# A change to a kernel

A Trainium2 kernel in raw Bass. Each change is traced through the code before it is run; then its result is given, and at the end why.

## The inputs

From the reference program:

~~~python
D_MODEL = 1024
BATCH = 1
SEQ = 256
DEPTH = 2
N_MEM = 256
BRANCH_WIDTH = 512
N_BRANCH = 3
MLA_HEADS = 8
MLA_NOPE = 64
MLA_ROPE = 32
MLA_QK = MLA_NOPE + MLA_ROPE
MLA_V = BRANCH_WIDTH // MLA_HEADS
Q_RANK = 384
KV_RANK = 256
ROPE_THETA = 10000.0
Q_BLOCK = 128
SG_CHUNK = 128
SG_GROUPS = 4
SG_WIDTH = BRANCH_WIDTH
X_HEADS = 4
X_HEAD_DIM = BRANCH_WIDTH // X_HEADS
D_FF = 2688
N_EXPERTS = 8
TOP_K = 2
D_FF_EXPERT = 3584
N_DENSE = (DEPTH + 1) // 2
N_MOE = DEPTH // 2
EPS = 1e-6
P_DQ = Q_RANK
P_DKV = KV_RANK
P_KR = MLA_ROPE
P_SG = 2 * SG_WIDTH
P_XQ = X_HEADS * X_HEAD_DIM
P_GATE = N_BRANCH * D_MODEL
P_TOTAL = P_DQ + P_DKV + P_KR + P_SG + P_XQ + P_GATE
SPLITS = [P_DQ, P_DQ + P_DKV, P_DQ + P_DKV + P_KR, P_DQ + P_DKV + P_KR + P_SG,
          P_DQ + P_DKV + P_KR + P_SG + P_XQ]
kernel_name = 'hybrid_mla_sgmlp_mem_moe_encoder'
~~~

The reference program's inputs, by name, type and shape:

~~~text
x: float32 [1, 256, 1024]
mem: float32 [1, 256, 1024]
positions: int32 [1, 256]
g_mix: float32 [2, 1024]
w_in: float32 [2, 1024, 5280]
g_q: float32 [2, 384]
g_kv: float32 [2, 256]
w_uq: float32 [2, 384, 768]
w_uk: float32 [2, 256, 512]
w_uv: float32 [2, 256, 512]
g_sg: float32 [2, 512]
w_s: float32 [2, 4, 128, 128]
b_s: float32 [2, 4, 128]
g_mem: float32 [1024]
w_mkv: float32 [2, 1024, 1024]
w_br: float32 [2, 3, 512, 1024]
b_gate: float32 [2, 3, 1024]
w_out: float32 [2, 1024, 1024]
g_ffn: float32 [2, 1024]
dense_w1: float32 [1, 1024, 2688]
dense_w3: float32 [1, 1024, 2688]
dense_w2: float32 [1, 2688, 1024]
w_router: float32 [1, 1024, 8]
moe_w1: float32 [1, 8, 1024, 3584]
moe_w3: float32 [1, 8, 1024, 3584]
moe_w2: float32 [1, 8, 3584, 1024]
g_final: float32 [1024]
~~~

## The kernel

This version passes the check below. Parts that the changes do not touch are left out, as marked.

~~~python
from contextlib import ExitStack
import numpy as np
import concourse.bass as bass
from concourse import mybir
F32 = mybir.dt.float32
F32R = mybir.dt.float32r
I32 = mybir.dt.int32
U32 = mybir.dt.uint32
ALU = mybir.AluOpType
ACT = mybir.ActivationFunctionType
AX_X = mybir.AxisListType.X
P = 128
CAP = 128
# ... lines 14 to 19 stand in the diff
EPS = 1e-6
TWO_PI = 6.283185307179586
# ... lines 22 to 24 left out
def plan_psum(depth, heads, x_heads, fcd, nblk):
    groups, used, turn = {}, [0] * 8, [0]
    def take(name, bank=None, among=(0, 1, 2, 3, 6, 7)):
        if bank is None:
            bank = among[turn[0] % len(among)]
# ... lines 30 to 39 stand in the diff
            take(("mv", l, t))
        for n in range(4):
            take(("nT", 3 * l + 1, n))
        for name in ("cq", "ckv", "sv", "su", "qx"):
            for t in range(2):
                take((name, l, t))
# ... lines 46 to 55 stand in the diff
            if step[0] != "O":
                take((step[0], l) + step[1:])
# ... lines 58 to 99 left out
def mixer_steps(heads, x_heads):
    steps = []
    fill = [(n, d) for n in (1, 2) for d in range(8)]
# ... lines 103 to 122 left out
def build(nc, x, mem, positions, g_mix, w_in, g_q, g_kv, w_uq, w_uk, w_uv, g_sg, w_s, b_s, g_mem,
          w_mkv, w_br, b_gate, w_out, g_ffn, dense_w1, dense_w3, dense_w2, w_router, moe_w1, moe_w3,
          moe_w2, g_final, out):
    DEPTH, D, PT = w_in.shape
    SEQ = x.shape[1]
    QR, KVR = g_q.shape[1], g_kv.shape[1]
    SG = g_sg.shape[1]
    G = w_s.shape[1]
    NBR, BW = w_br.shape[1], w_br.shape[2]
    NOPE, ROPE, H, XH = 64, 32, 8, 4
    QK = NOPE + ROPE
    FD, FE, NE = dense_w1.shape[2], moe_w1.shape[3], moe_w1.shape[1]
    T, KD = SEQ // P, D // P
    KB = BW // P
    FCD, FCM = FD // P, FE // P
    BD, BM = 2, 4
    ND, NM = -(-FCD // BD), FCM // BM
# ... lines 140 to 144 left out
    JOBS = NE * (-(-SEQ // CAP))
# ... lines 146 to 148 left out
    with ExitStack() as ctx:
        def sb(name, shape, dt=F32):
            return ctx.enter_context(nc.sbuf_tensor(name, shape, dt))
        def sem(name):
            return ctx.enter_context(nc.semaphore(name))
# ... lines 154 to 160 left out
        hn = sb("hn", [P, T, D])
        hT = [sb(f"hT_{i}", [P, KD, SEQ], F32R) for i in ("hi", "lo")]
        mT = [sb(f"mT_{i}", [P, KD, SEQ], F32R) for i in ("hi", "lo")]
        yT = [sb(f"yT_{i}", [P, 2, KB, SEQ], F32R) for i in ("hi", "lo")]
        cqkv = sb("cqkv", [P, T, QR + KVR + ROPE])
        cT = sb("cT", [P, 5, SEQ])
        sgv = sb("sgv", [P, T * SG])
        qxT = sb("qxT", [P, XH, SEQ])
        mkT = sb("mkT", [P, XH, SEQ])
        mv = sb("mv", [P, T, BW])
        pbuf = sb("pbuf", [P, T * D])
        ident = sb("ident", [P, P])
        lower = sb("lower", [P, P])
# ... lines 174 to 181 stand in the diff
        pos_f = sb("pos_f", [P, T])
        cos_t = sb("cos_t", [P, T, ROPE // 2])
        sin_t = sb("sin_t", [P, T, ROPE // 2])
        sumsq = sb("sumsq", [P, 12])
        rin = sb("rin", [P, 10])
# ... lines 187 to 193 left out
        wrt = sb("wrt", [P, KD, NE])
# ... lines 195 to 209 left out
        v_sb = scratch[:, 3072:3072 + T * BW].rearrange("p (t c) -> p t c", t=T)
# ... lines 211 to 220 left out
        sv = sgv[:, :].rearrange("p (t c) -> p t c", t=T)
        bs_row = hn[:, 0, 0:G * P]
        ws_raw = hn[:, 1, 0:G * P].rearrange("p (g j) -> p g j", g=G)
        wsT = hn[:, 1, G * P:].rearrange("p (g j) -> p g j", g=G)
        sig = cT[:, 0:2, :]
        ang = qxT[:, 0, 0:4 * T * ROPE // 2].rearrange("p (n t r) -> p n t r", n=4, t=T)
# ... lines 227 to 232 stand in the diff
        silu_m = junk.rearrange("p (n s) -> p n s", n=2)
# ... lines 234 to 248 stand in the diff
        ws_in = sem("ws_in")
        row_in = sem("row_in")
        pos_in = sem("pos_in")
        router_in = sem("router_in")
        gf_in = sem("gf_in")
        stored = sem("stored")
        raw_in = [sem(f"raw_in{i}") for i in range(RAW)]
        hi_ready = sem("hi_ready")
        lo_ready = sem("lo_ready")
        pool_step = sem("pool_step")
        consts = sem("consts")
# ... lines 260 to 268 left out
        vn_ready = sem("vn_ready")
# ... lines 270 to 276 left out
        silu_ready = sem("silu_ready")
        gap_ready = sem("gap_ready")
# ... lines 279 to 284 stand in the diff
        y_final = sem("y_final")
        def rows(w, c0, c1, r0=0, r1=None):
            r1 = w.shape[0] if r1 is None else r1
            return w[r0:r1, c0:c1].rearrange("(k p) c -> p k c", p=P)
        pieces, nth_piece = [], {}
        turn = 0
        def piece(key, slots, *parts, split=True, slot=None):
            nonlocal turn
            n_split = sum(1 for p in pieces if p[3] is not None)
            if slot is None:
                slot = turn % slots
                turn += 1
            nth_piece[key] = len(pieces)
            pieces.append((key, slot, parts, n_split if split else None))
        for l in range(DEPTH):
# ... lines 300 to 327 left out
            if l % 2 == 0:
                j = l // 2
                for b in range(ND + 1):
                    if b < ND:
                        z = min((b + 1) * BD * P, FD)
                        for name, w in (("w1", dense_w1), ("w3", dense_w3)):
                            piece((name, l, b), RAW, rows(w[j], b * BD * P, z))
                    if b:
# ... lines 336 to 341 stand in the diff
            if b:
                e_pieces += [("w2", b - 1, 0), ("w2", b - 1, 1)]
        e_pieces += [("w2", NM - 1, 0), ("w2", NM - 1, 1)]
# ... lines 345 to 351 stand in the diff
        def floats(n):
            return sum(src.shape[1] * src.shape[2] for src in pieces[n][2])
# ... lines 354 to 357 left out
        def full(eng, name, j=0):
            reached(eng, name, j)
            return banks[groups[name].bank]
        def read(eng, name, j=0):
            g = groups[name]
            eng.wait_ge(bank_free[g.bank], g.use + g.per * j)
        def free(ins, name):
            ins.then_inc(bank_free[groups[name].bank], 1)
# ... lines 366 to 373 left out
        def room(name, after=0):
            limit = marks[name][0] + after
            for m, n in enumerate(split_order):
                key, slot = pieces[n][:2]
                old = [("piece",) + pieces[split_order[m - SPLIT]][0]] if m >= SPLIT else []
                for q in range(n - 1, -1, -1):
                    if pieces[q][1] == slot:
                        if pieces[q][3] is None:
                            old.append(pieces[q][0])
                        break
                if slot >= MIX_RAW:
                    old.append(("o", key[1], T - 1))
                if any(marks[o][0] >= limit for o in old):
                    return m
# ... lines 388 to 407 stand in the diff
                           allow_small_or_imprecise_dtypes=True).then_inc(consts, 1)
            nc.gpsimd.iota(iota_e[:, :], pattern=[[1, NE]], base=0, channel_multiplier=0,
                           allow_small_or_imprecise_dtypes=True).then_inc(consts, 1)
            nc.gpsimd.memset(rank[:, :, :], -1.0).then_inc(consts, 1)
            nc.gpsimd.memset(comb[:, :, :], 0.0).then_inc(consts, 1)
        N_CONST = 6
        @block.tensor
        def _(pe):
            count, recording = 0, True
            def mark(ins, *names):
                nonlocal count
                count += 1
                ins.then_inc(products, 1)
                if recording:
                    for name in names:
                        marks[name] = [count, 0]
            def claim(name, j=0):
                g = groups[name]
                if g.use > 1:
                    pe.wait_ge(bank_free[g.bank], g.use - 1 + g.per * j)
                return banks[g.bank]
            def acc(bank, lhs, rhs, n):
                for k in range(n):
                    ins = nc.tensor.matmul(bank, lhs(k), rhs(k), start=(k == 0), stop=(k == n - 1))
                return ins
# ... lines 433 to 440 left out
            def weight(key, k):
                n = nth_piece[key]
                m = pieces[n][3]
                pe.wait_ge(lo_ready, m + 1)
                size = floats(n)
                return [w[:, m % SPLIT, 0:size].rearrange("p (k c) -> p k c", k=k) for w in (whi, wlo)]
            def raw_weight(key):
                n = nth_piece[key]
                raw_wait(pe, n)
                return raw[:, pieces[n][1], :]
# ... lines 451 to 459 stand in the diff
                    for t in range(T):
                        a = c * SEQ + t * P
                        ins = nc.tensor.transpose(b[:, a:a + P], src[:, t, tok(2 * n + c)], ident[:, :])
# ... lines 463 to 474 left out
            for l in range(DEPTH):
# ... lines 476 to 492 left out
                def transposed(name, src, norm=None):
                    for n in range(2):
                        w = weight((name, l, n), KD)
                        b = claim((name, l, n))
                        for c in range(2):
                            ins = acc3(b[:, c * SEQ:(c + 1) * SEQ], lambda a, k: w[a][:, k, tok(c)],
                                       lambda a, k: src[a][:, k, :], range(KD), True, True,
                                       None if n or c else norm)
# ... lines 501 to 506 stand in the diff
                token_major("cq", hT, 3 * l + 1)
                token_major("ckv", hT)
                token_major("sv", hT)
# ... lines 510 to 515 left out
                mark(ins, ("wsT", l))
                for t in range(T):
                    read(pe, ("ckv", l, t))
# ... lines 519 to 524 stand in the diff
                    w = raw_weight(("uq", l, n))[:, 0:3 * 384].rearrange("p (k c) -> p k c", k=3)
                    for t in range(T):
                        b = claim(("q", l, t, n))
# ... lines 528 to 530 left out
                for i, name in enumerate(("k", "v")):
                    for t in range(T):
# ... lines 533 to 545 stand in the diff
                    b = claim(name)
                    ins = acc3(b[:, 0:SEQ], lambda a, k: wg[a][:, k, tok(d % 2)], lambda a, k: hT[a][:, k, :],
                               range(KD), True, True)
# ... lines 549 to 561 left out
                for step in steps:
# ... lines 563 to 597 left out
                    elif kind in ("qT", "kT"):
# ... lines 599 to 601 left out
                        src = q_sb if kind == "qT" else k_sb
# ... lines 603 to 635 left out
                for n in range(2):
                    for k in range(2):
                        if n == 0:
                            pe.wait_ge(merged, KD * l + KD // 2 * (k + 1))
# ... lines 640 to 651 left out
                if l % 2 == 0:
                    def up(b_):
                        w1, w3 = weight(("w1", l, b_), KD), weight(("w3", l, b_), KD)
                        last = min(BD, FCD - b_ * BD) - 1
# ... lines 656 to 667 left out
                    def down(b_):
                        m = min(BD, FCD - b_ * BD)
                        w2 = weight(("w2", l, b_), m)
# ... lines 671 to 689 left out
            pe.wait_ge(router_in, 16)
# ... lines 691 to 699 left out
            pe.wait_ge(consts, N_CONST)
# ... lines 701 to 705 left out
            nc.tensor.matmul(b[:, 2 * NE:3 * NE], ones[:, :], mask[:, 0, :], start=True, stop=False)
            ins = nc.tensor.matmul(b[:, 2 * NE:3 * NE], ones[:, :], mask[:, 1, :], start=False, stop=True)
            mark(ins, ("rank", l))
# ... lines 709 to 716 stand in the diff
            def job(j):
                def e_weight(kind, b_, half):
                    i = e_at[kind, b_, half]
                    pe.wait_ge(lo_ready, E0 + i + 1 + PER_E * j)
# ... lines 721 to 735 left out
                def down(b_):
                    read(pe, ("eT", b_), j)
                    for half in range(2):
                        w = e_weight("w2", b_, half)
                        for n in range(2):
                            if b_ == 0 and half == 0:
                                claim(("ey", n), j)
                            last = b_ == NM - 1 and half == 1
# ... lines 744 to 751 left out
                for b_ in range(NM):
# ... lines 753 to 755 left out
                    up("w3", "e3", b_)
# ... lines 757 to 763 stand in the diff
                pe.wait_ge(sel_ready, j + 2)
# ... lines 765 to 768 left out
                read(pe, ("selT", 0), j)
                for n in range(2):
# ... lines 771 to 778 stand in the diff
                job(j)
# ... lines 780 to 788 left out
        def _(sp):
            last_in = {}
            def wait_slot(slot, scratch):
                if slot in last_in:
                    old = pieces[last_in[slot]]
                    if old[3] is None:
                        reached(sp, old[0])
                    else:
# ... lines 797 to 803 stand in the diff
                wait_slot(slot, key[1] if slot >= MIX_RAW and n_split is not None else None)
                offset = 0
                for src in parts:
                    chunks, width = src.shape[1], src.shape[2]
                    dst = raw[:, slot, offset:offset + chunks * width].rearrange("p (k c) -> p k c", k=chunks)
# ... lines 809 to 857 stand in the diff
                nonlocal n_hi
                for m in range(n_hi, m_end):
                    n = split_order[m]
                    raw_wait(act, n)
                    if m >= SPLIT:
                        reached(act, ("piece",) + pieces[split_order[m - SPLIT]][0])
                    nc.scalar.activation(whi[:, m % SPLIT, 0:floats(n)], raw[:, pieces[n][1], 0:floats(n)],
                                         ACT.Copy).then_inc(hi_ready, 1)
                n_hi = max(n_hi, m_end)
# ... lines 867 to 877 left out
            def norm_hi(i, dst, gain):
                for n in range(4):
                    b = full(act, ("nT", i, n))
                    for c in range(2):
                        k = 2 * n + c
                        ins = nc.scalar.activation(dst[0][:, k, :], b[:, c * SEQ:(c + 1) * SEQ], ACT.Copy,
                                                   scale=cols[:, gain + k:gain + k + 1])
                    ins.then_inc(hT_hi, 1)
# ... lines 886 to 898 stand in the diff
                        if l:
# ... lines 900 to 954 left out
                def unit_tanh(n, d):
# ... lines 956 to 962 left out
                    nc.scalar.activation(sig[:, u % 2, :], b[:, 0:SEQ], ACT.Tanh, scale=0.5,
                                         bias=half_gate[:, c:c + 1]).then_inc(tanh_ready, 1)
                own_squares()
                for step in steps:
# ... lines 967 to 987 left out
                    elif kind == "mo":
                        b = full(act, name)
                        nc.scalar.activation(yT[0][:, 1, step[1], :], b[:, 0:SEQ], ACT.Copy).then_inc(y_hi, 1)
# ... lines 991 to 997 left out
                for n in range(2):
                    hi_parts(room(("oT", l, n)))
                    b = full(act, ("oT", l, n))
                    nc.scalar.activation(yT[0][:, 0, 2 * n:2 * n + 2, :].rearrange("p h s -> p (h s)"), b[:, :],
                                         ACT.Copy).then_inc(y_hi, 1)
# ... lines 1003 to 1012 left out
                hi_parts(room(("out", l, 1, 1), 1))
# ... lines 1014 to 1020 stand in the diff
                            norm_hi(3 * l + 3, mT, c_of["mem"])
                        hi_parts(room(("up", l, c)))
# ... lines 1023 to 1028 stand in the diff
            def rows_T(name, n, j):
                b = full(act, name, j)
                for c in range(4):
                    ins = nc.scalar.activation(hselT[0][:, n, c * CAP:(c + 1) * CAP], b[:, c * CAP:(c + 1) * CAP],
                                               ACT.Copy, scale=cols[:, gain + 4 * n + c:gain + 4 * n + c + 1])
                ins.then_inc(rows_hi, 1)
# ... lines 1035 to 1041 stand in the diff
                        act.wait_ge(raw_in[i % RAW], 16 * (PER_E // RAW) * j + (e_base[i % RAW] + 16 * (i // RAW + 1)))
                        reached(act, ("e_piece",) + e_pieces[i - SPLIT], j if i >= SPLIT else j - 1)
                        nc.scalar.activation(whi[:, (E0 + i) % SPLIT, :], raw[:, i % RAW, :],
                                             ACT.Copy).then_inc(hi_ready, 1)
                    n_hi = max(n_hi, i_end)
                def hidden_hi(b_):
                    hi_parts(job_room(("eT", b_)))
                    b = full(act, ("eT", b_), j)
                    nc.scalar.activation(gated_m[0][:, b_ % 2, :], b[:, :], ACT.Copy).then_inc(g_hi, 1)
                for b_ in range(NM):
# ... lines 1052 to 1060 left out
                    else:
                        hi_parts(job_room(("selT", 0)))
# ... lines 1063 to 1075 stand in the diff
            overflow = act.value_load(more[0:1, 0:1], min_val=0, max_val=1)
            with act.If(overflow > 0):
# ... lines 1078 to 1083 left out
        def _(dve):
# ... lines 1085 to 1106 left out
            n_lo = 0
            def lo_parts(m_end):
                nonlocal n_lo
                for m in range(n_lo, m_end):
                    n = split_order[m]
                    size = floats(n)
                    dve.wait_ge(hi_ready, m + 1)
                    V.tensor_tensor(wlo[:, m % SPLIT, 0:size], raw[:, pieces[n][1], 0:size],
                                    whi[:, m % SPLIT, 0:size].bitcast(F32), ALU.subtract).then_inc(lo_ready, 1)
                n_lo = max(n_lo, m_end)
            def normalise(i, t):
                row_scale(i, t)
                V.tensor_scalar(hn[:, t, :], x_sb[:, t, :], rin[:, 6 + t:7 + t], None, ALU.mult).then_inc(hn_ready, 1)
            def normalise_memory():
                for t in range(T):
                    V.tensor_scalar(hn[:, t, :], hn[:, t, :], rin[:, 8 + t:9 + t], None, ALU.mult).then_inc(hn_ready, 1)
            def norm_lo(i, dst, gain):
                for n in range(4):
                    b = full(dve, ("nT", i, n))
                    dve.wait_ge(hT_hi, 4 * i + n + 1)
                    for c in range(2):
                        k = 2 * n + c
                        ins = V.scalar_tensor_tensor(out=dst[1][:, k, :], in0=b[:, c * SEQ:(c + 1) * SEQ],
# ... lines 1130 to 1146 stand in the diff
            for t in range(T):
                link(V.tensor_scalar(ang[:, 0, t, :], inv_freq[:, :], pos_f[:, t:t + 1], None, ALU.mult))
# ... lines 1149 to 1167 left out
            for l in range(DEPTH):
# ... lines 1169 to 1195 left out
                V.tensor_copy(nr[:, 0, 0:4], rin[:, 0:4]).then_inc(lat_inv, 1)
# ... lines 1197 to 1200 left out
                for t in range(T):
                    V.tensor_scalar(sv[:, t, :], sv[:, t, :], rin[:, 4 + t:5 + t], None,
                                    ALU.mult).then_inc(vn_ready, 1)
# ... lines 1204 to 1209 left out
                for n in range(3):
                    lo_parts(room(("cT", l, n)))
                    b = full(dve, ("cT", l, n))
                    for c in range(2 if n < 2 else 1):
                        k = 2 * n + c
# ... lines 1215 to 1224 stand in the diff
                for t in range(T):
                    lo_parts(room(("sg", l, t)))
# ... lines 1227 to 1233 left out
                for t in range(T):
                    read(dve, ("sg", l, t))
                    u = uT[:, :, t * P:(t + 1) * P]
# ... lines 1237 to 1242 stand in the diff
                    for t in range(T):
                        shape = [P, heads, h2]
# ... lines 1245 to 1259 left out
                def unit_merge(n, d):
# ... lines 1261 to 1273 left out
                    if n == 0:
                        link(V.tensor_copy(mT[0][:, d, :], mixT[:, d, :]))
                        V.tensor_tensor(mT[1][:, d, :], mixT[:, d, :], mT[0][:, d, :].bitcast(F32),
                                        ALU.subtract).then_inc(merged, 1)
                for step in steps:
# ... lines 1279 to 1282 left out
                    if kind in ("ms", "as"):
# ... lines 1284 to 1288 left out
                        V.tensor_scalar(nmax[:, nth % 2, :], rmax[:, nth % 2, :], -(XS if kind == "ms" else QS), None,
                                        ALU.mult).then_inc(max_ready, 1)
# ... lines 1291 to 1330 left out
                for n in range(2):
# ... lines 1332 to 1334 left out
                    part = [v[:, 0, 2 * n:2 * n + 2, :].rearrange("p h s -> p (h s)") for v in yT]
# ... lines 1336 to 1349 left out
                lo_parts(room(("out", l, 1, 1), 1))
                norm_lo(3 * l + 2, hT, c_of["ffn"] + l * KD)
# ... lines 1352 to 1358 stand in the diff
                            norm_lo(3 * l + 3, mT, c_of["mem"])
                        lo_parts(room(("up", l, c)))
                        dve.wait_ge(silu_ready, c + 1)
                        b = banks[groups["up", l, c].bank]
                        g = g32_d[:, c % 2, :]
                        part = [v[:, c // BD % 2, c % BD, :] for v in gated_d]
# ... lines 1365 to 1370 stand in the diff
            read(dve, ("logits", l))
            for t in range(T):
# ... lines 1373 to 1375 left out
            V.tensor_tensor(gap[:, 0, :], top_v[:, :, 1], top_v[:, :, 0], ALU.subtract).then_inc(gap_ready, 1)
            dve.wait_ge(consts, N_CONST)
# ... lines 1378 to 1403 left out
            V.tensor_scalar(more[:, :], most[:, 0:1], float(CAP), None, ALU.is_gt).then_inc(flag_ready, 1)
# ... lines 1405 to 1409 left out
            def rows_T(name, n, j, nth):
                b = full(dve, name, j)
                dve.wait_ge(rows_hi, nth)
                for c in range(4):
                    part = [v[:, n, c * CAP:(c + 1) * CAP] for v in hselT]
# ... lines 1415 to 1420 left out
            select(0)
# ... lines 1422 to 1428 stand in the diff
                        s = (E0 + i) % SPLIT
                        dve.wait_ge(hi_ready, PER_E * j + (E0 + i + 1))
                        V.tensor_tensor(wlo[:, s, :], raw[:, i % RAW, :], whi[:, s, :].bitcast(F32),
                                        ALU.subtract).then_inc(lo_ready, 1)
                    n_lo = max(n_lo, i_end)
                def hidden_lo(b_):
                    lo_parts(job_room(("eT", b_)))
                    b = full(dve, ("eT", b_), j)
                    dve.wait_ge(g_hi, NM * j + (b_ + 1))
                    free(V.tensor_tensor(gated_m[1][:, b_ % 2, :], b[:, :], gated_m[0][:, b_ % 2, :].bitcast(F32),
                                         ALU.subtract), ("eT", b_))
                for b_ in range(NM):
# ... lines 1441 to 1447 left out
                    if b_ == 1:
                        full(dve, ("selT", 0), j)
                        V.tensor_copy(cur[:, 0, :], rank[:, :, bass.ds(j + 1, 1)].rearrange("p t o -> p (t o)")).then_inc(cur_ready, 1)
# ... lines 1451 to 1463 stand in the diff
                        read(dve, name, j - 1)
                        b = full(dve, name, j)
# ... lines 1466 to 1471 stand in the diff
            overflow = dve.value_load(more[0:1, 0:1], min_val=0, max_val=1)
# ... lines 1473 to 1476 left out
            for t in range(T):
                row_scale(-1, t)
                V.scalar_tensor_tensor(out=hn[:, t, :], in0=x_sb[:, t, :], scalar=rin[:, 6 + t:7 + t], in1=gf_row,
                                       op0=ALU.mult, op1=ALU.mult).then_inc(y_final, 1)
# ... lines 1481 to 1495 left out
~~~

## The check

Each version is built for the chip and then run in the instruction-level simulator with its race detector on. The run must end, and the outputs must be finite and agree with the reference within bounds. A version can fail by a data race, a semaphore race, a deadlock, NaN or inf, wrong values, a read of memory that it has not written, or a refusal by the build. The simulator fills memory that was never written with NaN and refuses most reads of bytes that still belong to an earlier tile. The race detector takes semaphore waits and drains, with what follows from them, as order. Queue order serves between TensorE's matmuls and transposes, except in the row-tile case below; on another engine it does not order a compute instruction's write after an earlier compute instruction's read, whatever the distance. It also counts as data races, when nothing orders them, two engines on one PSUM bank and 32-partition quadrant, reads included; two matmuls from different row tiles of one tiling mode into one bank and quadrant; and two Pool instructions in which different Q7 cores both read or both write the same 16 partitions, the cores being counted from each operand's start partition. A wait on an engine's compute instruction covers its earlier compute instructions. Most reads of SBUF or PSUM bytes last written under another tensor's name are refused, padding included.

## Change 1, to the kernel above

~~~diff
--- before.py
+++ after.py
@@ -14,6 +14,7 @@
 RAW = 7
 MIX_RAW = 3
 SPLIT = 3
+EARLY = 1
 MEM_AT = 6
 SLOT = 2048
 HALF = 512
@@ -30,10 +31,11 @@
             turn[0] += 1
         used[bank] += 1
         groups[name] = Group(bank, used[bank])
+    take("mem_gain")
+    for n in range(4):
+        take(("nT", 0, n))
     take("vecs")
     for l in range(depth):
-        for n in range(4 if l == 0 else 0):
-            take(("nT", 3 * l, n))
         for n in range(2):
             take(("mk", l, n))
         for t in range(2):
@@ -46,10 +48,12 @@
         take(("wsT", l))
         for n in range(3):
             take(("cT", l, n))
+        for t in range(2):
+            take(("sg", l, t))
         for n in range(2):
             for t in range(2):
                 take(("q", l, t, n))
-        for name in ("k", "v", "sg"):
+        for name in ("k", "v"):
             for t in range(2):
                 take((name, l, t))
         for step in mixer_steps(heads, x_heads):
@@ -174,8 +178,8 @@
         ones = sb("ones", [P, P])
         iota_cap = sb("iota_cap", [P, CAP])
         iota_e = sb("iota_e", [P, NE])
-        n_vec = 2 * DEPTH * KD + KD + DEPTH * (3 + 2 + G) + DEPTH * NBR * KD
-        cols = sb("cols", [P, n_vec])
+        n_vec = 2 * DEPTH * KD + DEPTH * (3 + 2 + G) + DEPTH * NBR * KD
+        cols = sb("cols", [P, n_vec + KD])
         half_gate = sb("half_gate", [P, DEPTH * NBR * KD])
         inv_freq = sb("inv_freq", [P, ROPE // 2])
         pos_i = sb("pos_i", [P, T], I32)
@@ -227,6 +231,7 @@
         kr = cT[:, 2, 0:T * ROPE].rearrange("p (t o d) -> p t o d", t=T, o=1)
         gated_tmp = sgv[:, 0:2 * SEQ].rearrange("p (n s) -> p n s", n=2)
         vec_rows = sgv[0:n_vec, 0:P]
+        gain_rows = cqkv[0:KD, 0, 0:P]
         silu_d = junk.rearrange("p (n s) -> p n s", n=4)
         g32_d = pT_flat[:, 0:2 * SEQ].rearrange("p (n s) -> p n s", n=2)
         gated_d = [v[:, :, 0:BD, :] for v in yT]
@@ -234,15 +239,19 @@
         g32_m = pT_flat.rearrange("p (n s) -> p n s", n=2)
         gated_m = [v[:, :, 0:2, :].rearrange("p n a s -> p n (a s)") for v in yT]
         hselT = [v[:, :, 2:4, :].rearrange("p n a s -> p n (a s)") for v in yT]
-        y_sb = qxT[:, :, :].rearrange("p k s -> p (k s)")
-        sel = sgv[:, 0:T * CAP].rearrange("p (t s) -> p t s", t=T)
-        selT = sgv[:, T * CAP:2 * T * CAP].rearrange("p (t s) -> p t s", t=T)
+        hT_flat = [v[:, :, :].rearrange("p k s -> p (k s)") for v in hT]
+        y_part = [v[:, 0:D] for v in hT_flat]
+        sel = hT_flat[0][:, D:D + T * CAP].rearrange("p (t s) -> p t s", t=T)
+        selT = hT_flat[0][:, D + T * CAP:D + 2 * T * CAP].rearrange("p (t s) -> p t s", t=T)
+        hn_part = [v[:, :, :].rearrange("p k s -> p (k s)").rearrange("p (t c) -> p t c", t=T) for v in mT]
         gf_row = mkT[:, :, :].rearrange("p k s -> p (k s)")
         at, c_of = 0, {}
-        for name, n in (("mix", DEPTH * KD), ("ffn", DEPTH * KD), ("mem", KD), ("q", DEPTH * 3),
+        for name, n in (("mix", DEPTH * KD), ("ffn", DEPTH * KD), ("q", DEPTH * 3),
                         ("kv", DEPTH * 2), ("sg", DEPTH * G), ("gate", DEPTH * NBR * KD)):
             c_of[name] = at
             at += n
+        c_of["mem"] = n_vec
+        gain_in = sem("gain_in")
         vecs_in = sem("vecs_in")
         x_in = sem("x_in")
         mem_in = sem("mem_in")
@@ -279,6 +288,9 @@
         gap_exp = sem("gap_exp")
         mask_ready = sem("mask_ready")
         flag_ready = sem("flag_ready")
+        ey_hi = sem("ey_hi")
+        hn_hi = sem("hn_hi")
+        hn_lo = sem("hn_lo")
         y_hi = sem("y_hi")
         cur_ready = sem("cur_ready")
         sel_ready = sem("sel_ready")
@@ -336,6 +348,14 @@
                         piece(("w2", l, b - 1), RAW,
                               rows(dense_w2[j], 0, D, (b - 1) * BD * P, min(b * BD * P, FD)))
         E0 = sum(1 for p in pieces if p[3] is not None)
+        def e_source(kind, b, half, e, shift=0):
+            if kind == "w2":
+                r0 = (b * BM + half * BM // 2) * P
+                src = moe_w2[0, shift:, :, :][e, r0:r0 + BM // 2 * P, :]
+            else:
+                w = moe_w1 if kind == "w1" else moe_w3
+                src = w[0, shift:, :, :][e, half * D // 2:(half + 1) * D // 2, b * BM * P:(b + 1) * BM * P]
+            return src.rearrange("(k p) c -> p k c", p=P)
         e_pieces = []
         for b in range(NM):
             e_pieces += [("w1", b, 0), ("w1", b, 1), ("w3", b, 0), ("w3", b, 1)]
@@ -345,7 +365,9 @@
         PER_E = len(e_pieces)
         assert PER_E % RAW == 0 and PER_E % SPLIT == 0
         e_at = {key: i for i, key in enumerate(e_pieces)}
-        e_base = [16 * sum(len(p[2]) for p in pieces if p[1] == s) for s in range(RAW)]
+        for i in range(EARLY):
+            piece(("e", i), RAW, e_source(*e_pieces[i], 0))
+        e_base = [16 * sum(len(p[2]) for p in pieces if p[1] == s and p[0][0] != "e") for s in range(RAW)]
         def raw_wait(eng, n):
             s = pieces[n][1]
             eng.wait_ge(raw_in[s], 16 * sum(len(p[2]) for p in pieces[:n + 1] if p[1] == s))
@@ -388,20 +410,30 @@
             return len(split_order)
         def job_room(name, after=0):
             limit = marks[name][0] + after
-            return sum(1 for i in range(PER_E)
+            return sum(1 for i in range(PER_E + EARLY)
                        if i < SPLIT or marks[("e_piece",) + e_pieces[i - SPLIT]][0] < limit)
         block = ctx.enter_context(nc.Block())
         @block.gpsimd
         def _(pool):
-            n = 0
-            for tile, value in ((ident, 0.0), (lower, 1.0), (ones, 1.0)):
-                nc.gpsimd.memset(tile[:, :], value).then_inc(pool_step, 1)
+            nc.gpsimd.memset(ident[:, :], 0.0).then_inc(pool_step, 1)
+            pool.wait_ge(pool_step, 1)
+            nc.gpsimd.affine_select(out=ident[:, :], in_=ident[:, :], compare_op=ALU.not_equal, fill=1.0,
+                                    base=0, pattern=[[-1, P]], channel_multiplier=1).then_inc(consts, 1)
+            for name, v in (("mix", g_mix), ("ffn", g_ffn), ("q", g_q), ("kv", g_kv), ("sg", g_sg)):
+                n = v.shape[0] * v.shape[1] // P
+                pool.dma_start(vec_rows[c_of[name]:c_of[name] + n, :],
+                               v.rearrange("l (k p) -> (l k) p", p=P)).then_inc(vecs_in, 16)
+            pool.dma_start(vec_rows[c_of["gate"]:n_vec, :],
+                           b_gate.rearrange("l n (k p) -> (l n k) p", p=P)).then_inc(vecs_in, 16)
+            pool.dma_start(pos_i[:, :], positions[0].rearrange("(t p) -> p t", p=P),
+                           allow_slow_non_contiguous=True).then_inc(pos_in, 16)
+            pool.dma_start(wrt[:, :, :], w_router[0].rearrange("(k p) e -> p k e", p=P)).then_inc(router_in, 16)
+            for tile in (lower, ones):
+                nc.gpsimd.memset(tile[:, :], 1.0).then_inc(pool_step, 1)
             for i in range(ROPE // 2):
                 f = np.float32(1.0) / np.power(np.float32(10000.0), np.float32(2 * i) / np.float32(ROPE))
                 nc.gpsimd.memset(inv_freq[:, i:i + 1], float(f)).then_inc(pool_step, 1)
             pool.wait_ge(pool_step, 3)
-            nc.gpsimd.affine_select(out=ident[:, :], in_=ident[:, :], compare_op=ALU.not_equal, fill=1.0,
-                                    base=0, pattern=[[-1, P]], channel_multiplier=1).then_inc(consts, 1)
             nc.gpsimd.affine_select(out=lower[:, :], in_=lower[:, :], compare_op=ALU.is_gt, fill=0.0,
                                     base=0, pattern=[[1, P]], channel_multiplier=-1).then_inc(consts, 1)
             nc.gpsimd.iota(iota_cap[:, :], pattern=[[1, CAP]], base=0, channel_multiplier=0,
@@ -451,9 +483,9 @@
             def tok(t):
                 return slice(t * P, (t + 1) * P)
             pe.wait_ge(consts, 1)
-            pe.wait_ge(vecs_in, 16 * 7)
-            b = claim("vecs")
-            mark(nc.tensor.transpose(b[:, 0:n_vec], vec_rows, ident[0:n_vec, 0:n_vec]), "vecs")
+            pe.wait_ge(gain_in, 16)
+            b = claim("mem_gain")
+            mark(nc.tensor.transpose(b[:, 0:KD], gain_rows, ident[0:KD, 0:KD]), "mem_gain")
             def transpose_rows(name, src, n):
                 b = claim(name)
                 for c in range(min(2, src.shape[2] // P - 2 * n)):
@@ -501,6 +533,9 @@
                         mark(ins, (name, l, n), ("piece", name, l, n))
                 if l == 0:
                     transpose_norm(0)
+                    pe.wait_ge(vecs_in, 16 * 6)
+                    b = claim("vecs")
+                    mark(nc.tensor.transpose(b[:, 0:n_vec], vec_rows, ident[0:n_vec, 0:n_vec]), "vecs")
                 transposed("mk", mT, 3 * l)
                 token_major("mv", mT)
                 transpose_norm(3 * l + 1)
@@ -519,6 +554,13 @@
                     read(pe, ("cq", l, t))
                 for n in range(3):
                     transpose_rows(("cT", l, n), cqkv[:, :, 0:QR + KVR], n)
+                pe.wait_ge(vn_ready, T * (l + 1))
+                read(pe, ("wsT", l))
+                for t in range(T):
+                    b = claim(("sg", l, t))
+                    for g in range(G):
+                        ins = nc.tensor.matmul(b[:, tok(g)], sv[:, t, tok(g)], wsT[:, g, :], start=True, stop=True)
+                    mark(ins, ("sg", l, t))
                 for n in range(3):
                     read(pe, ("cT", l, n))
                 for n in range(2):
@@ -533,13 +575,6 @@
                         b = claim((name, l, t))
                         ins = acc(b[:, :], lambda k: cT[:, 3 + k, tok(t)], lambda k: w[:, 2 * i + k, :], 2)
                         mark(ins, (name, l, t), *([("ukv", l)] if i and t else []))
-                pe.wait_ge(vn_ready, T * (l + 1))
-                read(pe, ("wsT", l))
-                for t in range(T):
-                    b = claim(("sg", l, t))
-                    for g in range(G):
-                        ins = nc.tensor.matmul(b[:, tok(g)], sv[:, t, tok(g)], wsT[:, g, :], start=True, stop=True)
-                    mark(ins, ("sg", l, t))
                 def unit(n, d):
                     name = ("unit", l, n, d)
                     wg = weight(("gate", l, n, d // 2), KD)
@@ -709,8 +744,12 @@
             def gather(name, n, j):
                 b = claim(name, j)
                 for c in range(4):
-                    ins = acc(b[:, c * CAP:(c + 1) * CAP], lambda t: hn[:, t, tok(4 * n + c)], lambda t: sel[:, t, :], T)
+                    for t in range(T):
+                        for a in range(2):
+                            ins = nc.tensor.matmul(b[:, c * CAP:(c + 1) * CAP], hn_part[a][:, t, tok(4 * n + c)],
+                                                   sel[:, t, :], start=(t + a == 0), stop=(t + a == T))
                 mark(ins, name)
+            pe.wait_ge(hn_lo, T)
             pe.wait_ge(sel_ready, 1)
             for n in range(2):
                 gather(("gather0", l, n), n, 0)
@@ -757,7 +796,7 @@
                     if b_ == 0:
                         b = claim(("selT", 0), j)
                         for t in range(T):
-                            ins = nc.tensor.transpose(b[:, tok(t)], sel[:, t, :], ident[:, :])
+                            ins = nc.tensor.transpose(b[:, tok(t)], sel[:, t, :].bitcast(F32), ident[:, :])
                         mark(ins, ("selT", 0))
                     if b_:
                         down(b_ - 1)
@@ -771,8 +810,9 @@
                     read(pe, ("ey", n), j)
                     for t in range(T):
                         b = claim(("scatter", 2 * n + t), j)
-                        ins = nc.tensor.matmul(b[:, :], selT[:, t, :], y_sb[:, n * HALF:(n + 1) * HALF],
-                                               start=True, stop=True)
+                        for a in range(2):
+                            ins = nc.tensor.matmul(b[:, :], selT[:, t, :], y_part[a][:, n * HALF:(n + 1) * HALF],
+                                                   start=(a == 0), stop=(a == 1))
                         mark(ins, ("scatter", 2 * n + t))
             before, names = count, set(marks)
             with pe.Fori(0, NE) as j:
@@ -797,7 +837,8 @@
                         sp.wait_ge(lo_ready, old[3] + 1)
                 if scratch is not None:
                     read(sp, ("o", scratch, T - 1))
-            sp.dma_start(hn[:, :, :], mem[0].rearrange("(t p) c -> p t c", p=P)).then_inc(mem_in, 16)
+            for t in range(T):
+                sp.dma_start(hn[:, t, :], mem[0, t * P:(t + 1) * P, :]).then_inc(mem_in, 16)
             for n, (key, slot, parts, n_split) in enumerate(pieces):
                 if n == MIX_RAW:
                     sp.dma_start(x_sb[:, :, :], x[0].rearrange("(t p) c -> p t c", p=P)).then_inc(x_in, 16)
@@ -809,49 +850,36 @@
                     sp.dma_start(dst, src).then_inc(raw_in[slot], 16)
                     offset += chunks * width
                 last_in[slot] = n
-            def job_loads(j, e, first_job):
-                for i, (kind, b, half) in enumerate(e_pieces):
+            def job_loads(j, e, last):
+                if not last:
+                    sp.snap(e * (D * FE) * 4)
+                for i in range(EARLY, PER_E + EARLY):
                     slot = i % RAW
-                    if first_job and i < RAW:
-                        wait_slot(slot, DEPTH - 1 if slot >= MIX_RAW else None)
+                    sp.wait_ge(lo_ready, E0 + i - RAW + 1 + PER_E * j)
+                    if i < PER_E:
+                        src = e_source(*e_pieces[i], e)
                     else:
-                        sp.wait_ge(lo_ready, E0 + i - RAW + 1 + PER_E * j)
-                    if kind == "w2":
-                        r0 = (b * BM + half * BM // 2) * P
-                        src = moe_w2[0, e, r0:r0 + BM // 2 * P, :]
-                    else:
-                        src = (moe_w1 if kind == "w1" else moe_w3)[0, e, half * D // 2:(half + 1) * D // 2,
-                                                                  b * BM * P:(b + 1) * BM * P]
-                    src = src.rearrange("(k p) c -> p k c", p=P)
+                        src = e_source(*e_pieces[i - PER_E], 0 if last else e, 0 if last else 1)
                     dst = raw[:, slot, :].rearrange("p (k c) -> p k c", k=src.shape[1])
                     sp.dma_start(dst, src).then_inc(raw_in[slot], 16)
-            job_loads(0, 0, True)
-            with sp.Fori(1, NE) as e:
+            with sp.Fori(0, NE - 1) as e:
                 job_loads(e, e, False)
+            job_loads(NE - 1, NE - 1, True)
             read(sp, ("nT", 3 * DEPTH - 1, 3))
             sp.dma_start(gf_row, g_final.partition_broadcast(P)).then_inc(gf_in, 16)
             sp.wait_ge(flag_ready, 1)
             overflow = sp.value_load(more[0:1, 0:1], min_val=0, max_val=1)
             with sp.If(overflow > 0):
-                with sp.Fori(0, JOBS - NE) as e:
+                with sp.Fori(0, NE - 1) as e:
                     job_loads(e + NE, e, False)
+                job_loads(JOBS - 1, NE - 1, True)
             for t in range(T):
                 sp.wait_ge(y_final, t + 1)
                 sp.dma_start(out[0, t * P:(t + 1) * P, :], hn[:, t, :]).then_inc(stored, 16)
             sp.wait_ge(stored, 16 * T)
         @block.scalar
         def _(act):
-            act.dma_start(vec_rows[c_of["mem"]:c_of["mem"] + KD, :],
-                          g_mem.rearrange("(k p) -> k p", p=P)).then_inc(vecs_in, 16)
-            for name, v in (("mix", g_mix), ("ffn", g_ffn), ("q", g_q), ("kv", g_kv), ("sg", g_sg)):
-                n = v.shape[0] * v.shape[1] // P
-                act.dma_start(vec_rows[c_of[name]:c_of[name] + n, :],
-                              v.rearrange("l (k p) -> (l k) p", p=P)).then_inc(vecs_in, 16)
-            act.dma_start(vec_rows[c_of["gate"]:n_vec, :],
-                          b_gate.rearrange("l n (k p) -> (l n k) p", p=P)).then_inc(vecs_in, 16)
-            act.dma_start(pos_i[:, :], positions[0].rearrange("(t p) -> p t", p=P),
-                          allow_slow_non_contiguous=True).then_inc(pos_in, 16)
-            act.dma_start(wrt[:, :, :], w_router[0].rearrange("(k p) e -> p k e", p=P)).then_inc(router_in, 16)
+            act.dma_start(gain_rows, g_mem.rearrange("(k p) -> k p", p=P)).then_inc(gain_in, 16)
             n_sq = 0
             n_hi = 0
             def hi_parts(m_end):
@@ -886,13 +914,14 @@
             n_unit = 0
             for l in range(DEPTH):
                 if l == 0:
-                    act.wait_ge(mem_in, 16)
                     for t in range(T):
+                        act.wait_ge(mem_in, 16 * (t + 1))
                         square(hn[:, t, :], D, 10 + t)
-                    read(act, "vecs")
+                    read(act, "mem_gain")
                     hi_parts(2)
                     norm_hi(0, mT, c_of["mem"])
                     hi_parts(SPLIT)
+                    read(act, "vecs")
                     act.wait_ge(x_in, 16)
                 for n in range(2):
                     for t in range(T):
@@ -1014,7 +1043,8 @@
                 norm_hi(3 * l + 2, hT, c_of["ffn"] + l * KD)
                 own_squares()
                 if l % 2 == 0:
-                    act.dma_start(hn[:, :, :], mem[0].rearrange("(t p) c -> p t c", p=P)).then_inc(mem_in, 16)
+                    for t in range(T):
+                        act.dma_start(hn[:, t, :], mem[0, t * P:(t + 1) * P, :]).then_inc(mem_in, 16)
                     for c in range(FCD):
                         if c == MEM_AT:
                             hi_parts(room(("nT", 3 * l + 3, 0)))
@@ -1023,6 +1053,8 @@
                         b = full(act, ("up", l, c))
                         nc.scalar.activation(silu_d[:, c % 4, :], b[:, 0:SEQ], ACT.Silu).then_inc(silu_ready, 1)
                     hi_parts(room(("y", l, 3), 1))
+            for t in range(T):
+                nc.scalar.activation(hn_part[0][:, t, :], hn[:, t, :], ACT.Copy).then_inc(hn_hi, 1)
             act.wait_ge(gap_ready, 1)
             nc.scalar.activation(gap[:, 1, :], gap[:, 0, :], ACT.Exp).then_inc(gap_exp, 1)
             gain = c_of["ffn"] + (DEPTH - 1) * KD
@@ -1035,7 +1067,7 @@
             for n in range(2):
                 rows_T(("gather0", DEPTH - 1, n), n, 0)
             def expert(j):
-                n_hi = 0
+                n_hi = EARLY
                 def hi_parts(i_end):
                     nonlocal n_hi
                     for i in range(n_hi, i_end):
@@ -1063,13 +1095,14 @@
                         b = full(act, ("selT", 0), j)
                         free(nc.scalar.activation(selT.rearrange("p t s -> p (t s)"), b[:, 0:T * P],
                                                   ACT.Copy), ("selT", 0))
-                for n in range(2):
-                    hi_parts(job_room(("gather", n)))
+                hidden_hi(NM - 1)
+                for n in range(2):
                     rows_T(("gather", n), n, j)
-                hidden_hi(NM - 1)
-                hi_parts(PER_E)
-                b = full(act, ("ey", 0), j)
-                free(nc.scalar.activation(y_sb[:, 0:HALF], b[:, :], ACT.Copy), ("ey", 0))
+                hi_parts(job_room(("ey", 0)))
+                for n in range(2):
+                    b = full(act, ("ey", n), j)
+                    nc.scalar.activation(y_part[0][:, n * HALF:(n + 1) * HALF], b[:, :], ACT.Copy).then_inc(ey_hi, 1)
+                hi_parts(PER_E + EARLY)
             with act.Fori(0, NE) as j:
                 expert(j)
             act.wait_ge(flag_ready, 1)
@@ -1130,17 +1163,20 @@
                                                      scalar=cols[:, gain + k:gain + k + 1],
                                                      in1=dst[0][:, k, :].bitcast(F32), op0=ALU.mult, op1=ALU.subtract)
                     free(ins, ("nT", i, n))
-            b = full(dve, "vecs")
-            V.tensor_copy(cols[:, :], b[:, 0:n_vec])
-            free(V.tensor_scalar(half_gate[:, :], b[:, c_of["gate"]:n_vec], 0.5, None, ALU.mult), "vecs")
-            read(dve, "vecs")
+            b = full(dve, "mem_gain")
+            free(V.tensor_copy(cols[:, n_vec:], b[:, 0:KD]), "mem_gain")
+            read(dve, "mem_gain")
             dve.wait_ge(squares, N_SQ[0])
             means(8, 10, sumsq[:, 10:12], D)
             inv_sqrt(8, 10)
             normalise_memory()
             lo_parts(2)
             norm_lo(0, mT, c_of["mem"])
+            b = full(dve, "vecs")
+            V.tensor_copy(cols[:, 0:n_vec], b[:, 0:n_vec])
+            free(V.tensor_scalar(half_gate[:, :], b[:, c_of["gate"]:n_vec], 0.5, None, ALU.mult), "vecs")
             lo_parts(SPLIT)
+            read(dve, "vecs")
             dve.wait_ge(pos_in, 16)
             dve.wait_ge(pool_step, 3 + ROPE // 2)
             link(V.tensor_copy(pos_f[:, :], pos_i[:, :]))
@@ -1215,10 +1251,6 @@
                         g = c_of["q"] + l * 3 + k if k < 3 else c_of["kv"] + l * 2 + k - 3
                         ins = V.tensor_scalar(cT[:, k, :], b[:, c * SEQ:(c + 1) * SEQ], cols[:, g:g + 1], None, ALU.mult)
                     free(ins, ("cT", l, n))
-                for t in range(T):
-                    lo_parts(room(("v", l, t)))
-                    b = full(dve, ("v", l, t))
-                    free(V.tensor_scalar(v_sb[:, t, :], b[:, :], rin[:, 2 + t:3 + t], None, ALU.mult), ("v", l, t))
                 dve.wait_ge(row_in, 16 * (l + 1))
                 for n in range(2):
                     read(dve, ("su", l, n))
@@ -1237,6 +1269,10 @@
                     link(V.tensor_tensor(u, u, mixed[:, t, :].rearrange("p (g i) -> p g i", g=G), ALU.mult))
                 link(V.tensor_copy(yT[0][:, 0, :, :], uT))
                 V.tensor_tensor(yT[1][:, 0, :, :], uT, yT[0][:, 0, :, :].bitcast(F32), ALU.subtract).then_inc(yb_ready, 1)
+                for t in range(T):
+                    lo_parts(room(("v", l, t)))
+                    b = full(dve, ("v", l, t))
+                    free(V.tensor_scalar(v_sb[:, t, :], b[:, :], rin[:, 2 + t:3 + t], None, ALU.mult), ("v", l, t))
                 def rotate(dst, src, heads, ready):
                     h2 = ROPE // 2
                     tmp = sgv[:, :].rearrange("p (n t h r) -> p n t h r", n=4, t=T, h=H)[:, :, :, 0:heads, :]
@@ -1352,7 +1388,7 @@
                 if l % 2 == 0:
                     for c in range(FCD):
                         if c == MEM_AT - 2:
-                            dve.wait_ge(mem_in, 32)
+                            dve.wait_ge(mem_in, 16 * 2 * T)
                             normalise_memory()
                         if c == MEM_AT:
                             lo_parts(room(("nT", 3 * l + 3, 0)))
@@ -1365,6 +1401,10 @@
                         link(V.tensor_tensor(g, silu_d[:, c % 4, :], b[:, SEQ:2 * SEQ], ALU.mult))
                         link(V.tensor_copy(part[0], g))
                         free(V.tensor_tensor(part[1], g, part[0].bitcast(F32), ALU.subtract), ("up", l, c))
+            for t in range(T):
+                dve.wait_ge(hn_hi, t + 1)
+                V.tensor_tensor(hn_part[1][:, t, :], hn[:, t, :], hn_part[0][:, t, :].bitcast(F32),
+                                ALU.subtract).then_inc(hn_lo, 1)
             l = DEPTH - 1
             b = full(dve, ("logits", l))
             free(V.tensor_copy(logits[:, :, :].rearrange("p t e -> p (t e)"), b[:, 0:T * NE]), ("logits", l))
@@ -1422,7 +1462,7 @@
             for n in range(2):
                 rows_T(("gather0", l, n), n, 0, n + 1)
             def expert(j):
-                n_lo = 0
+                n_lo = EARLY
                 def lo_parts(i_end):
                     nonlocal n_lo
                     for i in range(n_lo, i_end):
@@ -1451,13 +1491,16 @@
                         V.tensor_copy(cur[:, 1, :], comb[:, :, bass.ds(j, 1)].rearrange("p t o -> p (t o)")).then_inc(cur_ready, 1)
                         dve.wait_ge(cur_ready, 2 * j + 3)
                         select(j + 1)
-                for n in range(2):
-                    lo_parts(job_room(("gather", n)))
+                hidden_lo(NM - 1)
+                for n in range(2):
                     rows_T(("gather", n), n, j, 2 * j + (n + 3))
-                hidden_lo(NM - 1)
-                lo_parts(PER_E)
-                b = full(dve, ("ey", 1), j)
-                free(V.tensor_copy(y_sb[:, HALF:D], b[:, :]), ("ey", 1))
+                lo_parts(job_room(("ey", 0)))
+                for n in range(2):
+                    b = full(dve, ("ey", n), j)
+                    dve.wait_ge(ey_hi, 2 * j + (n + 1))
+                    part = [v[:, n * HALF:(n + 1) * HALF] for v in y_part]
+                    free(V.tensor_tensor(part[1], b[:, :], part[0].bitcast(F32), ALU.subtract), ("ey", n))
+                lo_parts(job_room(("scatter", 0)))
                 for n in range(2):
                     for t in range(T):
                         name = ("scatter", 2 * n + t)
@@ -1466,6 +1509,7 @@
                         xs = x_sb[:, t, n * HALF:(n + 1) * HALF]
                         free(V.scalar_tensor_tensor(out=xs, in0=b[:, :], scalar=cur[:, 1, t:t + 1], in1=xs,
                                                     op0=ALU.mult, op1=ALU.add), name)
+                lo_parts(PER_E + EARLY)
             with dve.Fori(0, NE) as j:
                 expert(j)
             dve.wait_ge(flag_ready, 1)
~~~

### Trace

1. Hunks in order.
- `EARLY = 1`; `plan_psum`: "mem_gain" and `("nT",0,n)` come first, then "vecs"; "sg" moves ahead of "q".
- `cols` is split: `n_vec` vector columns, then KD gain columns.
- `gain_rows` lies in `cqkv`; `y_part`, `sel`, `selT` move to `hT`; `hn_part` lies in `mT`.
- New semaphores: `gain_in`, `ey_hi`, `hn_hi`, `hn_lo`.
- `e_source`; one early expert piece; `e_base` and `job_room` adjusted.
- Pool: `ident` first, then the vector, position and router DMAs.
- PE: "mem_gain" transpose, late "vecs", early "sg", two-part gather and scatter.
- SP: `mem` in T loads; `job_loads` reshaped.
- ACT: one gain DMA, per-t `mem_in` waits, split `mem` reload, `hn_part[0]`, "ey" order.
- DVE: gain copy, late "vecs", "v" after "sg", `hn_part[1]`, "ey" low parts, `lo_parts` placement.

2. Do the vector counts fit? `n_vec` = 32 + 2·(3+2+4) + 48 = 98 and `c_of["mem"]` = 98; `cols` is 106 wide. `vec_rows` takes 98 partitions. Pool issues mix, ffn, q, kv, sg and gate: six DMAs, and PE waits `16 * 6`, the full total, so no partial count is used. `gain_in` gets one DMA and a wait for 16.

3. Pool constants: `ident` memset gives `pool_step` 1, waited before `affine_select`, whose increment makes `consts` 1. Then `lower` and `ones` give 3 and the sixteen `inv_freq` memsets 19 = `3 + ROPE // 2`. `consts` ends at ident, lower, two iotas, rank, comb: 6 = `N_CONST`. Counts agree.

4. PSUM turn: mem_gain takes bank 0, nT(0,0..3) banks 1, 2, 3, 6, vecs bank 7, mk(0,0) bank 0 again. PE claims in that order. DVE frees mem_gain before the norm and vecs after `norm_lo(0, ...)`. PE's vecs transpose needs no earlier release of bank 7, so no cycle forms. ACT reads gain columns after `read(act, "mem_gain")`, and the others after `read(act, "vecs")`.

5. The memory load. SP now runs, for t = 0 and 1, `sp.dma_start(hn[:, t, :], ...).then_inc(mem_in, 16)` with nothing between the two. ACT runs `act.wait_ge(mem_in, 16 * (t + 1))` then `square(hn[:, t, :], D, 10 + t)`. At t = 0 the wait is for 16. Is 16 reached only by the first load? Both transfers are in flight on one semaphore, and its total can reach 32. The Trainium skill's page on DMA bandwidth and descriptors says each engine posts its own +1, that completion is not FIFO per issuing engine, and that two DMAs in flight sharing one semaphore can satisfy a wait before the earlier one has landed. For example, twelve increments from load 0 plus four from load 1 satisfy the wait while four engines of load 0 are still writing. No line between `dma_start` t = 0 and t = 1 waits for the first. Thus different increments can meet the wait for 16, and ACT may square rows of `hn[:, 0, :]` still being written.

6. Does another ordering cover it? The code before the change issued one load and waited for 16, unambiguous. The other DMA counts printed wait for complete totals: `raw_in` sums every part of a piece, and `stored` waits `16 * T`. The second wait, 32 at t = 1, is a full total, but it comes after the first square. Nothing closes the t = 0 wait.

7. The reload: ACT issues T loads and DVE waits `16 * 2 * T` = 64 = 32 + 32, the full total. Closed.

8. `hn_part` in `mT`: ACT's writes follow `norm_hi(3 * l + 2, ...)`, whose "nT" banks come after the last "out" matmuls reading `mT`. DVE waits `hn_hi` t+1, and PE waits `hn_lo` T. Ordered. `start=(t + a == 0)` and `stop=(t + a == T)` hold at the first pair (0,0) and the last pair (1,1), since T = 2.

9. `sel` and `y_part` in `hT`: DVE writes `sel` after `full(dve, ("logits", l))`, and `select(j + 1)` follows `full(dve, ("selT", 0), j)`. `y_part` is 1024 wide and `sel`/`selT` fill 1024–1535, inside 2048. The transposed `sel` is bitcast to F32 to match `ident`. The lines that write `sel` inside `select` are left out.

10. "ey": ACT reads bank n, increments `ey_hi`; DVE waits `2 * j + (n + 1)` before reading the same bank, and alone frees it. For j = 0 the values are 1, 2; for j = 7, 15, 16. PE's `read(pe, ("ey", n), j)` then covers both parts. No bank conflict.

11. Early piece: for job 0, `e_pieces[0]` must land in slot 0, because `job_loads` starts at 1 with `slot = i % RAW`. The value of `turn` there depends on left-out lines 300–327, so it stays open. PER_E = 42; i = 42 has slot 0 and split slot `(E0 + 42) % 3 = E0 % 3`, consistent with the next job's i = 0. The last job loads expert 0 ahead for the overflow loop.

12. "sg" ahead of "q": PE waits `vn_ready` and `wsT`, both moved together with the block. DVE evacuates "sg" before "v", as PE now produces them. Where `mixed` lies is left out.

13. Weighing: the wait in step 5 is ambiguous on the printed lines, at the very start, and holds on every schedule as an order defect. The data consequence, a read of `hn[:, 0, :]` during its load, is the same fault and would be met through that wait. Step 11 is unverified. The forecast is a semaphore race on `mem_in`.

Verdict before the run: it fails with a semaphore race (chance of passing: 20 in 100).

### Result

The version failed with a semaphore race.

~~~text
SemaphoreRace: Activation (I-8035) waits for semaphore $112 mem_in >= 16, which can be met by SP (I-7030) (incremented it to 16) and also by SP (I-7031) (incremented it to 32): on hardware the wait may pass after either.
~~~

## Trying a fix

Step 5 found this fault: `mem_in >= 16` can be met by SP I-7030 or by I-7031, the two loads of `hn`. The repair needs one semaphore per row tile; a first wait for 32 would undo the split. The reload and its DVE wait follow the same counting.

~~~diff
--- before.py
+++ after.py
@@ -255,5 +255,5 @@
         vecs_in = sem("vecs_in")
         x_in = sem("x_in")
-        mem_in = sem("mem_in")
+        mem_in = [sem(f"mem_in{t}") for t in range(T)]
         ws_in = sem("ws_in")
         row_in = sem("row_in")
@@ -839,5 +839,5 @@
                     read(sp, ("o", scratch, T - 1))
             for t in range(T):
-                sp.dma_start(hn[:, t, :], mem[0, t * P:(t + 1) * P, :]).then_inc(mem_in, 16)
+                sp.dma_start(hn[:, t, :], mem[0, t * P:(t + 1) * P, :]).then_inc(mem_in[t], 16)
             for n, (key, slot, parts, n_split) in enumerate(pieces):
                 if n == MIX_RAW:
@@ -916,5 +916,5 @@
                 if l == 0:
                     for t in range(T):
-                        act.wait_ge(mem_in, 16 * (t + 1))
+                        act.wait_ge(mem_in[t], 16)
                         square(hn[:, t, :], D, 10 + t)
                     read(act, "mem_gain")
@@ -1045,5 +1045,5 @@
                 if l % 2 == 0:
                     for t in range(T):
-                        act.dma_start(hn[:, t, :], mem[0, t * P:(t + 1) * P, :]).then_inc(mem_in, 16)
+                        act.dma_start(hn[:, t, :], mem[0, t * P:(t + 1) * P, :]).then_inc(mem_in[t], 16)
                     for c in range(FCD):
                         if c == MEM_AT:
@@ -1389,5 +1389,6 @@
                     for c in range(FCD):
                         if c == MEM_AT - 2:
-                            dve.wait_ge(mem_in, 16 * 2 * T)
+                            for t in range(T):
+                                dve.wait_ge(mem_in[t], 32)
                             normalise_memory()
                         if c == MEM_AT:
~~~

Each semaphore now gets 16 from its first load and 16 from its reload. ACT issues the reload after its own waits for 16, so neither 16 nor 32 can be met by the other load. T = 2 costs one more semaphore. The larger risk is a second fault hidden behind this early one, in the early expert piece, whose slot rests on left-out lines, or in the moved "sg" and `sel` storage; a pass is somewhat likelier than not. Chance of passing: 66 in 100.

The patched version passed the check.

The run confirms that one semaphore per row tile clears the race, and no second fault showed in the early piece or in the moved "sg" and `sel`; the check runs the version in the simulator, not on a chip. The patch cures the fault and keeps the split: ACT can still square t = 0 before t = 1 has landed. The reload's DVE wait, now 32 on each semaphore, was already a full total before. No other printed line waits on `mem_in` or increments it. One semaphore per row tile was not strictly needed: if SP waited for 16 between the two loads, the second load's increments would come after those that the wait counts, but the two loads could no longer be in flight together.

## Why change 1 failed

The deciding rule is that an increment which a wait for a count does not count must be ordered after the wait, or after the increments that the wait counts; the Trainium skill's DMA page shows what goes wrong for transfers in flight that share a semaphore, since each engine posts its own increment. Before the change one load fed `mem_in` ahead of the wait for 16, and ACT issued the reload only after that wait, so 16 was unambiguous. On a chip the sum of squares can be wrong, as that page reports stale reads in such a case.

The trace in hindsight. The forecast was right, for the right cause. Step 5 decided it, and step 6 found no line that orders the two loads. Step 8's order after the "out" matmuls, step 9's `select` and step 12's `mixed` rest on left-out lines, as does step 11's slot for the early piece. The patched version leaves all of these as the change wrote them and passes, so none of them hid a second fault that the check finds.

To carry over. When one DMA is split into several on one semaphore, check each wait for less than the sum of all increments that can be in flight; a separate semaphore for each load in flight removes the ambiguity, and so does issuing the next load only after the earlier one has landed.
